# A change to a kernel

A Trainium2 kernel in Tile. Each change is traced through the code before it is run; then its result is given, and at the end why.

## The inputs

From the reference program:

~~~python
D_MODEL = 1024
BATCH = 1
SEQ = 256
DEPTH = 2
N_MIXERS = 2
N_MLA_LAYERS = (DEPTH + 1) // 2
N_DIL_LAYERS = DEPTH // 2
MLA_HEADS = 16
MLA_NOPE = 64
MLA_ROPE = 32
MLA_QK = MLA_NOPE + MLA_ROPE
MLA_V = 64
Q_LORA = 3 * D_MODEL // 8
KV_LORA = D_MODEL // 4
MLA_IN = Q_LORA + KV_LORA + MLA_ROPE
ROPE_THETA = 10000.0
Q_BLOCK = 128
DIL_GROUPS = ((128, 1), (512, 4), (2048, 16))
N_DIL_GROUPS = len(DIL_GROUPS)
DIL_HEADS = 16
DIL_HEAD_DIM = 64
DIL_IN = N_DIL_GROUPS * 3 * DIL_HEADS * DIL_HEAD_DIM
N_BUCKETS = 32
MAX_DISTANCE = 1024
D_FF = 4 * D_MODEL
N_MOD = 6
EPS = 1e-6
DEPTH_2 = 1
CHUNK = 64
MIX_WIDTH = D_MODEL
LRU_WIDTH = MIX_WIDTH // 2
LRU_BLOCKS = 8
LRU_BLOCK = LRU_WIDTH // LRU_BLOCKS
CONV_WIDTH = 4
LRU_C = 8.0
ATT_WIDTH = MIX_WIDTH - LRU_WIDTH
ATT_HEADS = 8
ATT_HEAD_DIM = ATT_WIDTH // ATT_HEADS
LEFT_CHUNKS = 8
BAND_CHUNKS = LEFT_CHUNKS + 1
REL_CLIP = 128
MEM_LEN = 256
MEM_HEADS = 4
MEM_HEAD_DIM = D_MODEL // MEM_HEADS
PEER_HEADS = 8
N_KEYS = 128
def setup_inputs(seed=0):
    out = dict(first_inputs(seed))
    for name, value in second_inputs(seed + 1).items():
        if name != "x":
            out[name + "_2"] = value
    return out
def setup_inputs(seed=0):
    import zlib
    import numpy as np
    out = dict(_drawn_inputs(seed))
    spreads = {}
    factors = {'norm_mix': 4.784,
     'mla_g_qa': 8.0,
     'mla_g_kva': 3.97,
     'mla_g_q': 8.0,
     'mla_g_k': 8.0,
     'dil_g_q': 8.0,
     'dil_g_k': 8.0,
     'rel_bias': 2.779,
     'conv_b_2': 2.688,
     'gate_a_b_2': 8.0,
     'gate_x_b_2': 8.0,
     'norm_grp_a_2': 3.547,
     'norm_grp_b_2': 3.643,
     'norm_cross_2': 8.0,
     'norm_mem_2': 8.0,
     'norm_ffn_2': 23.756,
     'norm_final_2': 7.937}
    for name, (base, spread) in spreads.items():
        noise = np.random.default_rng([zlib.crc32(name.encode()), seed]).standard_normal(out[name].shape)
        drawn = base * np.exp(spread * noise) if base else spread * noise
        out[name] = jnp.asarray(drawn.astype(out[name].dtype))
    for name, factor in factors.items():
        out[name] = (out[name] * factor).astype(out[name].dtype)
    return out
~~~

## The kernel

This version passes the check below. Parts that the changes do not touch are left out, as marked.

~~~python
import itertools
import math
from contextlib import ExitStack, nullcontext
import numpy as np
import concourse.bass as bass
import concourse.tile as tile
from concourse import mybir
from concourse._compat import with_exitstack
F32 = mybir.dt.float32
F32R = mybir.dt.float32r
BF = mybir.dt.bfloat16
F16 = mybir.dt.float16
# ... lines 13 to 17 left out
T = 256
D = 1024
# ... lines 20 to 35 left out
def _consts():
# ... lines 37 to 40 left out
    c["b64"] = b
# ... lines 42 to 84 left out
def layout(inp):
# ... lines 86 to 92 left out
    cols, off, n = {}, {}, 0
    for l in range(2):
        cols[f"ada_b{l}"] = _col(i["ada_b"][l])
        cols[f"norm_mix{l}"] = _col(i["norm_mix"][l])
        cols[f"norm_mlp{l}"] = _col(i["norm_mlp"][l])
    cols["g_qa"] = _col(i["mla_g_qa"][0])
    cols["g_kva"] = _col(i["mla_g_kva"][0])
    for s in "qk":
        g = i[f"mla_g_{s}"][0]
        cols[f"g_{s}n"] = np.tile(g[:64], 2)[:, None]
        cols[f"g_{s}r"] = np.tile(g[64:], 4)[:, None]
        cols[f"dg_{s}"] = np.tile(i[f"dil_g_{s}"][0], (1, 2)).T
    cols["norm_mix2"] = _col(i["norm_mix_2"][0])
    cols["conv_w"] = i["conv_w_2"][0].reshape(4, 4, 128).transpose(2, 0, 1).reshape(128, 16)
    for s in ("conv_b", "gate_a_b", "gate_x_b", "lru_lambda", "norm_grp_a", "norm_grp_b",
              "norm_cross", "norm_mem", "norm_ffn"):
        cols[s] = _col(i[s + "_2"][0])
    arr = list(cols.values())
    o["cols"] = np.concatenate(arr, axis=1)
# ... lines 112 to 176 left out
def _coloff():
    widths = [("ada_b0", 48), ("norm_mix0", 8), ("norm_mlp0", 8), ("ada_b1", 48), ("norm_mix1", 8),
              ("norm_mlp1", 8), ("g_qa", 3), ("g_kva", 2), ("g_qn", 1), ("g_qr", 1), ("dg_q", 3),
              ("g_kn", 1), ("g_kr", 1), ("dg_k", 3), ("norm_mix2", 8), ("conv_w", 16), ("conv_b", 4),
# ... lines 181 to 190 left out
def program(ctx: ExitStack, tc, I, out, co, stop=None):
# ... lines 192 to 201 left out
    tmp = pre.enter_context(pool("tmp"))
    K = cst.tile([128, CONST.shape[1]], F32, name="const")
    C = cst.tile([128, I["cols"].shape[1]], F32, name="cols")
    K2 = pk.tile([128, CONST2.shape[1]], F32, name="const2")
    ONES = {}
# ... lines 207 to 210 left out
    k2 = lambda n: ONES[n] if n in ONES else K2[:, COFF2[n][0]:COFF2[n][0] + COFF2[n][1]]
    cc = lambda n, j=0, w=1: C[:, co[n][0] + j:co[n][0] + j + w]
# ... lines 213 to 244 left out
    def lin(ps, w, X, m, kcs=1, p=None, aside=iter(())):
        if p is None:
            p = ps.tile([128, X[0].shape[2]], F32, name="acc")
        for c in range(kcs):
            H, L = slab(w[m * kcs + c])
            next(aside, None)
            for k in range(8):
                s = slice(128 * k, 128 * k + 128)
                kk = 8 * c + k
                mm3(p, (H[:, s], L[:, s]), (X[0][:, kk], X[1][:, kk]), kk == 0, kk == 8 * kcs - 1)
        return p
    def lin_tok(ps, w, X, emit, perm=None, kts=8, ns=2):
# ... lines 257 to 272 left out
    def rsqrt(r, p, tp=None, kept=lambda i: i):
        n, w = p.shape
        tp = tp or tmp
        h = tp.tile([128, w], F32, name="rs_h", bufs=2)[:n]
        t = tp.tile([128, w], F32, name="rs_t", bufs=2)[:n]
        nc.scalar.activation(h, p, AF.Ln, bias=kc("eps")[:n])
        nc.scalar.activation(h, h, AF.Exp, bias=kc("lnh")[:n], scale=-0.5)
        nc.scalar.activation(t, h, AF.Square, scale=2.0)
        kept(nc.vector.scalar_tensor_tensor(t, p, EPS, t, op0=OP.add, op1=OP.mult))
        kept(nc.vector.scalar_tensor_tensor(r, t, 3.0, h, op0=OP.subtract, op1=OP.mult, reverse0=True))
        return r
# ... lines 284 to 291 left out
    def rstd_of(ps, sqs, ones, n=None, r=None):
# ... lines 293 to 295 left out
        return rsqrt(tmp.tile([128, T], F32, name="rstd", bufs=2) if r is None else r, p)
    def square(v):
        sq = tmp.tile([128, T], F32, name="sq", bufs=3)
        nc.scalar.activation(sq, v, AF.Square)
        return sq
    def sums(tiles, n):
        acc = tmp.tile([128, T], F32, name="ssq", bufs=2)
        nc.scalar.activation(acc, tiles(0), AF.Square)
        for k in range(1, n - 1):
            nc.gpsimd.tensor_tensor(acc, acc, square(tiles(k)), op=OP.add)
        return acc, square(tiles(n - 1))
    def pair(w=T):
        return [act.tile([128, 8, w], F32R, name="h" + s) for s in "HL"]
    def split(X, k, v, view=lambda v: v):
# ... lines 310 to 312 left out
    def normed(tiles, n, r, g, X, k0=0, shift=None):
        for k in range(n):
            h = tmp.tile([128, T], F32, name="hn", bufs=3)
            nc.vector.scalar_tensor_tensor(h, tiles(k), g(k), r, op0=OP.mult, op1=OP.mult)
            if shift is not None:
                h2 = tmp.tile([128, T], F32, name="hs", bufs=3)
                nc.scalar.activation(h2, h, AF.Identity, bias=shift(k))
                h = h2
            split(X, k0 + k, h)
        return X
    xt = lambda k: x[:, k]
    xsq = []
    def x_squares(m):
        if m == 0:
            xsq[:] = [tmp.tile([128, T], F32, name="ssq", bufs=2)]
            nc.scalar.activation(xsq[0], x[:, 0], AF.Square)
        elif m < 7:
            nc.gpsimd.tensor_tensor(xsq[0], xsq[0], square(x[:, m]), op=OP.add)
        else:
            xsq.append(square(x[:, 7]))
# ... lines 333 to 336 left out
    def shifts(l, half, X, k=0, n=8):
        c = 24 * half + k
        v = MOD[l][:, c:c + n, None].to_broadcast([128, n, 2])
        split([p[:, k:k + n, T:].rearrange("p a b -> p () a b") for p in X], 0, v)
    def residual(ps, w, X, gate=None, kcs=1, aside=iter(()), nxt=None):
        for m in range(8):
            p = lin(ps, w, X, m, kcs, aside=aside)
# ... lines 344 to 348 left out
            if nxt is not None:
                gained(nxt[0], m, nxt[1](m))
    def x_rstd(pn, cols=True, r=None):
        r = rstd_of(pn, xsq, k2("o1024"), r=r)
        return (r, columns(pn, r)) if cols else r
    def columns(pn, r):
        rc = tmp.tile([128, 2], F32, name="rc", bufs=2)
# ... lines 356 to 364 left out
    def evict(o, p):
        alt[0] += 1
        if alt[0] % 2:
            nc.scalar.activation(o, p, AF.Copy)
        else:
            nc.vector.tensor_copy(o, p)
    cond = ada_pool.tile([128, 1024], F32, name="cond")
    MOD = [pk.tile([128, 48], F32, name=f"mod{l}") for l in range(2)]
    GA = [pk.tile([128, 16], F32, name=f"ga{l}") for l in range(2)]
    def silu_c(mp, ps):
# ... lines 375 to 383 left out
        for n in range(2):
# ... lines 385 to 387 left out
            evict(cond[:, 512 * n:512 * n + 512], p.rearrange("p a b -> p (a b)"))
    def ada_tile(l, j, pool_too=False, tp=None, bufs=2, behind=False):
        raw = (tp or ada_pool).tile([128, 1024], F32, name="araw", bufs=bufs)
        (late if behind else dma)(raw, I["adaT"][l, j])
        if pool_too:
            nc.gpsimd.tensor_tensor(raw, raw, cond, op=OP.mult)
            nc.scalar.activation(raw, raw, AF.Copy, accum_out=MOD[l][:, j:j + 1])
            return
        nc.vector.tensor_tensor_reduce(raw, raw, cond, scale=1.0, scalar=0.0, op0=OP.mult, op1=OP.add,
                                       accum_out=MOD[l][:, j:j + 1])
    def ada_end(l, part):
        s = slice(8 * part, 8 * part + 8)
        nc.vector.tensor_add(MOD[l][:, s], MOD[l][:, s], cc(f"ada_b{l}", 8 * part, 8))
        if part % 3 == 1:
            n = ("norm_mix", "norm_mlp")[part // 3]
            o = slice(8 * (part // 3), 8 * (part // 3) + 8)
            nc.vector.scalar_tensor_tensor(GA[l][:, o], MOD[l][:, s], 1.0, cc(f"{n}{l}", 0, 8),
                                           op0=OP.add, op1=OP.mult)
    def ada_part(l, parts, pool_of=2, *where):
        for part in parts:
            for j in range(8 * part, 8 * part + 8):
                ada_tile(l, j, j % pool_of == 0, *where)
            ada_end(l, part)
    def ada_steps(l, parts, pool_of=2):
        for part in parts:
            for j in range(8 * part, 8 * part + 8):
                ada_tile(l, j, j % pool_of == 0, behind=True)
                if j % 8 == 7:
                    ada_end(l, part)
                yield
    def mod_normed(l, half):
        with pool("psn", space=PS) as pn:
            r = rstd_of(pn, xsq, k2("o1024"))
        return normed(xt, 8, r, lambda k: GA[l][:, 8 * half + k:8 * half + k + 1], pair(),
                      shift=lambda k: MOD[l][:, 24 * half + k:24 * half + k + 1])
    def gate_col(l, half):
        return lambda m: MOD[l][:, 24 * half + 16 + m:24 * half + 17 + m]
    def shifted(l, half):
        X = pair(T + 2)
        shifts(l, half, X)
        return X, lambda k: GA[l][:, 8 * half + k:8 * half + k + 1]
    def joined(o, p, r, f):
        t = tmp.tile([128, T], F32, name="hn", bufs=3)
        c = tmp.tile([128, 1], F32, name="sh", bufs=4)
        nc.vector.tensor_mul(t, p[:, :T], r)
        nc.scalar.activation(c, p[:, T:T + 1], AF.Copy)
        nc.scalar.activation(o, t, f, bias=c)
        return o
    def mlp(l, X, aside=iter(()), g=None):
        with pool("mlp") as mp, pool("psm", 4, space=PS) as ps:
            hid = [mp.tile([128, 32, T], F32R, name="hid" + s, bufs=1) for s in "HL"]
            def up(m, p):
                v = joined(tmp.tile([128, T], F32, name="hs", bufs=3), p, r, AF.Relu)
                nc.gpsimd.tensor_tensor(v, v, v, op=OP.mult)
                split(hid, m, v)
            pend = []
            for m in range(32):
                pend.append((m, lin(ps, I[f"w1_{l}"], X, m)))
                if m == 0:
                    r = x_rstd(ps, cols=False)
                if m > 0:
# ... lines 449 to 455 stand in the diff
        PT = ps.tile([128, 2, T], F32, name=tag, bufs=bufs)
        pt = mp.tile([128, 2, T], F32, name="pt", bufs=2)
        for b, t in blocks:
            nc.tensor.transpose(PT[:, b, 128 * t:128 * t + 128], P[:, t, 128 * b:128 * b + 128], ident)
        if (1, 0) in blocks:
            nc.scalar.activation(pt, PT, AF.Copy)
        else:
            nc.scalar.activation(pt[:, 0], PT[:, 0], AF.Copy)
            nc.scalar.activation(pt[:, 1, 128:], PT[:, 1, 128:], AF.Copy)
        return pt
    def add_max(o, a, b, mx):
        nc.vector.tensor_tensor_reduce(o, a, b, scale=1.0, scalar=-3.0e38, op0=OP.add, op1=OP.max, accum_out=mx)
    def merged(a, b):
        for x in a:
            yield
            next(b, None)
            yield
        yield from b
    opair = {}
    def attend(ps, mp, P, h, vcols, done, tag="PT", bufs=2):
        pt = transposed(ps, mp, P, tag=tag, bufs=bufs)
        i = h % 2
        if i == 0:
            opair[0] = ps.tile([128, T], F32, name="o", bufs=1)
        o = opair[0]
        for b in range(2):
            nc.tensor.matmul(o[64 * i:64 * i + 64], vcols(b), pt[:, b], start=b == 0, stop=b == 1)
        if i == 1:
            done(h // 2, o)
    def softmax(P, S, scale=None, cols=None):
        mx = tmp.tile([128, 2], F32, name="mx", bufs=4)
        ng = tmp.tile([128, 2], F32, name="ng", bufs=4)
        su = tmp.tile([128, 2], F32, name="sums", bufs=4)
        nc.vector.reduce_max(mx, S, axis=AX.X)
        if cols is None:
            nc.vector.tensor_scalar(ng, mx, -scale, None, op0=OP.mult)
        else:
            nc.vector.tensor_mul(ng, mx, cols[1])
        for b in range(2):
            nc.scalar.activation(P[:, b], S[:, b], AF.Exp, bias=ng[:, b:b + 1],
                                 scale=scale if cols is None else cols[0][:, b:b + 1],
                                 accum_out=su[:, b:b + 1])
        nc.vector.reciprocal(su, su)
        for b in range(2):
            nc.vector.tensor_scalar(P[:, b], P[:, b], su[:, b:b + 1], None, op0=OP.mult)
    def halves(v, w, p=None):
        n = v.shape[0]
        H, L = (p.tile([n, w], F32R, name="r8" + s, bufs=2) if p else tmp.tile([128, w], F32R, name="hn" if s == "H" else "hs", bufs=3)[:n]
# ... lines 504 to 511 left out
    def rope_tables(start):
# ... lines 513 to 518 left out
        for nm, quarter in (("sin", 0.0), ("cos", 0.25)):
            kf = tmp.tile([128, T], F32, name="hn", bufs=3)
# ... lines 521 to 538 left out
    def mla(sin, cos, X, r):
        with pool("mla") as mp:
# ... lines 541 to 543 left out
            with pool("mlap") as lp, pool("psacc", 5, space=PS) as pa, pool("psss", space=PS) as ps:
                def rope(o, a, b):
                    t1 = tmp.tile([128, T], F32, name="hn", bufs=3)
                    t2 = tmp.tile([128, T], F32, name="hs", bufs=3)
# ... lines 548 to 555 left out
                def aside(n):
# ... lines 557 to 564 left out
                for m in (3, 4, 0, 1, 2):
                    aside(PL[0])
                    joined(lat[:, m], lin(pa, w, X, m), r, AF.Identity)
                    if m == 4:
                        rl = rstd_of(pa, [square(lat[:, 3]), square(lat[:, 4])], k2("o256"))
                        normed(lambda k: lat[:, 3 + k], 2, rl, lambda k: cc("g_kva", k), XK)
                pr = [joined(lp.tile([128, T], F32, name="rotn", bufs=4), lin(pa, w, X, m), r, AF.Identity) for m in (5, 6)]
                rope(kr, *pr)
                rl = rstd_of(pa, [square(lat[:, k]) for k in range(3)], k2("o384"))
                normed(lambda k: lat[:, k], 3, rl, lambda k: cc("g_qa", k), XQ)
                have = {}
                def tile_of(w, X, kts, m):
                    p = pa.tile([128, T], F32, name="acc")
# ... lines 578 to 584 left out
                def head_rstd(ss):
                    return halves(rsqrt(tmp.tile([128, T], F32, name="rstd", bufs=2)[:8], ss), T, lp)
                def norm_heads(o, raw, rop, r8, g, half):
                    t = [lp.tile([128, T], F32, name="rotn", bufs=4) for _ in range(2)]
                    h = 8 * half
                    for j in range(2):
                        b = pa.tile([128, T], F32, name="acc")
                        spread(b, 8 + j, r8)
                        nc.vector.scalar_tensor_tensor(t[j], rop[(2 * half + j) % len(rop)], cc(f"g_{g}r"), b,
# ... lines 594 to 596 left out
                    for m in range(4):
                        b = pa.tile([128, T], F32, name="acc")
                        spread(b, m, r8)
                        v = raw[:, 4 * half + m]
                        nc.vector.scalar_tensor_tensor(v, v, cc(f"g_{g}n"), b, op0=OP.mult, op1=OP.mult)
# ... lines 602 to 614 left out
                for m in range(8):
# ... lines 616 to 619 left out
                    sums_of(kss[-1], k2("indn")[:, 16 * (m % 4):16 * (m % 4) + 8], square(p), m % 4 == 0, False)
                    if m % 4 == 3:
                        sums_of(kss[-1], k2("one")[:32, :8], ksq[:32], False, True)
# ... lines 623 to 627 left out
                def project_q(j):
                    if j % 2 == 0:
                        qss.append(ps.tile([8, T], F32, name="ss", bufs=2))
                    for i in range(2):
# ... lines 632 to 634 left out
                        sums_of(qss[-1], k2("indn")[:, 16 * (m % 4):16 * (m % 4) + 8], square(p), m % 4 == 0, False)
                    pr = tile_of(I["w_qb"], XQ, 3, 4 * j + 2)
                    rope(rot[:, j], pr, tile_of(I["w_qb"], XQ, 3, 4 * j + 3))
                    sums_of(qss[-1], k2("indr")[:, 16 * (j % 2):16 * (j % 2) + 8], square(rot[:, j]), False, j % 2 == 1)
                def project_v(n):
                    lin_tok(pa, I["w_kvv"][n:n + 1], XK, lambda t, _, p: evict(V[:, t, 512 * n:512 * n + 512], p), kts=2, ns=1)
# ... lines 641 to 643 left out
                aside(PL[1])
                norm_heads(KK, kraw, [kr], kr8[0], "k", 0)
                project_q(1)
                aside(PL[2])
# ... lines 648 to 652 left out
                aside(PL[3])
                norm_heads(Q, qraw, rots, qr8[0], "q", 0)
                aside(PL[4])
# ... lines 656 to 662 left out
                for h in range(16 + 2):
                    if h < 16:
                        S = pa.tile([128, 2, T], F32, name="acc")
# ... lines 666 to 670 left out
                    aside(PL[5])
                    if h > 1:
                        i = h - 2
                        pt = transposed(pa, lp, Ps.pop(i), tag="acc", bufs=5)
# ... lines 675 to 682 left out
                nxt = shifted(0, 1)
                residual(pa, I["w_mla_o"], O, gate_col(0, 0), nxt=nxt)
        return nxt[0]
# ... lines 686 to 688 left out
    def t5():
        with pool("t5", side="right") as mp, pool("pst5", space=PS, side="right") as ps:
# ... lines 691 to 702 left out
            tH = mp.tile([128, 192], F32R, name="tH")
            tL = mp.tile([128, 192], F32R, name="tL")
            nc.scalar.activation(tH, tf, AF.Copy)
            nc.vector.tensor_sub(tL, tf, tH)
            bd = [dram.tile([128, w], BF, name=f"buck_d{g}") for g, w in enumerate(WB)]
            for s, (c0, w) in enumerate(((0, 192), (192, 192), (384, 128), (512, 128))):
                pk = mp.tile([128, 192], I32, name="pk")[:, :w]
                late(pk, I["posk"][:, c0:c0 + w])
                fk = []
                for j, p in enumerate(parts):
                    f = half(pk, *p, "k")
                    fk.append(mp.tile([128, 192], F32, name=f"d{j}")[:, :w])
                    nc.vector.tensor_scalar(fk[j], f, fq[j][:, s:s + 1], None, op0=OP.subtract)
                rel, b = fk
                nc.vector.scalar_tensor_tensor(rel, rel, 65536.0, b, op0=OP.mult, op1=OP.add)
                nc.vector.tensor_scalar(b, rel, 0.0, -16.0, op0=OP.is_le, op1=OP.mult)
                nc.vector.scalar_tensor_tensor(rel, rel, -1.0, rel, op0=OP.mult, op1=OP.max)
                for th in TH:
                    nc.vector.scalar_tensor_tensor(b, rel, float(th), b, op0=OP.is_ge, op1=OP.add)
                if s < 2:
                    win = mp.tile([128, 192], F32, name="win")
                    late(win, I["window"][:, c0:c0 + w])
                    nc.vector.tensor_mul(b, b, win)
                bb = mp.tile([128, 192], BF, name="bb")[:, :w]
                nc.vector.tensor_scalar(bb, b, 16.0, None, op0=OP.add)
                g = s // 2
                dma(bd[g][:, w * (s % 2):w * (s % 2) + w], bb)
                yield
            for g, w in enumerate(WB):
                M = 4 * NH[g]
                CH = 1024
                for c in range(0, 32 * w, CH):
                    br = mp.tile([128, CH], BF, name="br", bufs=2)
                    dma(br, bass.AP(tensor=bd[g].tensor, offset=bd[g].offset + c, ap=[[32 * w, 4], [0, 32], [1, CH]]))
                    oh = mp.tile([128, CH], F32R, name="oh", bufs=1)
                    nc.vector.tensor_scalar(oh, br, kc("bid"), None, op0=OP.is_equal)
                    ob = mp.tile([128, CH], F32, name="ob", bufs=2)[:M]
                    tc0 = 64 * g
                    for n in range(0, CH, 512):
                        p = ps.tile([128, 512], F32, name="t5acc", bufs=2)[:M]
                        nc.tensor.matmul(p, tH[:, tc0:tc0 + M], oh[:, n:n + 512], start=True, stop=False)
                        nc.tensor.matmul(p, tL[:, tc0:tc0 + M], oh[:, n:n + 512], start=False, stop=True)
                        evict(ob[:, n:n + 512], p)
# ... lines 746 to 754 stand in the diff
            og = {}
            ST = mp.tile([128, 3, 2, 2, 16], F32, name="ST")
            S0 = mp.tile([128, 2, 2, 16], F32, name="S0")
            st_ = lambda g: ST[:, g] if g else S0
            at = lambda u: (u % 3, u // 3)
            Pz = [mp.tile([128, 2, T], F32, name=f"Pz{i}") for i in range(5)]
            for p in Pz:
                nc.gpsimd.memset(p[:, 0, 192:], 0.0)
                nc.gpsimd.memset(p[:, 1, :64], 0.0)
            def by(g):
                def pm(v, t=None):
                    v = v.rearrange("p (t i) -> p t i" if g == 0 else "p (i t) -> p t i", t=2)
                    return v if t is None else v[:, t]
                return pm
            Vs, qk = {}, {}
            def project(u, s):
                g, j = at(u)
                if j % 4 == 0 and s == "q":
# ... lines 773 to 786 stand in the diff
                pm = by(g)
                w = 192 if g == 0 else 128
                q, k = qk.pop((u, "q")), qk.pop((u, "k"))
                for h in (2 * j, 2 * j + 1):
                    if h % 2 == 0:
                        bsrc = bias_d[min(g, 1)][16 * max(g - 1, 0):16 * max(g - 1, 0) + 16]
                        B = mp.tile([128, 2, 2, w], F32, name="B" if g else "B0", bufs=4 if g else 2)
                        for t in range(2):
                            dma(B[:, t], bsrc[h:h + 2].rearrange("h q (t k) -> q t h k", t=2)[:, t])
                            if g:
                                nc.gpsimd.tensor_tensor(B[:, t], B[:, t], k2(f"m{g}")[:, None, :].to_broadcast([128, 2, 128]),
                                                        op=OP.add)
                    bh = B[:, :, h % 2]
                    rows = slice(64 * (h % 2), 64 * (h % 2) + 64)
                    S = ps.tile([128, 2, w], F32, name="S", bufs=3)
                    for t in range(2):
                        kt = k[rows, 64 * t:64 * t + 192] if g == 0 else pm(k[rows], t)
                        nc.tensor.matmul(S[:, t], pm(q[rows], t), kt, start=True, stop=True)
                    sb = mp.tile([128, 2, 192], F32, name="sb", bufs=2)[:, :, :w]
                    for t in range(2):
                        add_max(sb[:, t], S[:, t], bh[:, t], st_(g)[:, t, 0, h:h + 1])
                    ng = tmp.tile([128, 2], F32, name="ng", bufs=4)
                    nc.vector.tensor_scalar(ng, st_(g)[:, :, 0, h], -1.0, None, op0=OP.mult)
                    P = Pz[(2 * u + h % 2) % 5]
                    for t in range(2):
                        o = P[:, t, 64 * t:64 * t + 192] if g == 0 else P[:, t, 64:192]
                        nc.scalar.activation(o, sb[:, t], AF.Exp, bias=ng[:, t:t + 1], accum_out=st_(g)[:, t, 1, h:h + 1])
            def values(u):
                g, j = at(u)
                pm = by(g)
                for h in (2 * j, 2 * j + 1):
                    vc = lambda b: Vs[g, h // 8][:, b, 64 * (h % 8):64 * (h % 8) + 64]
                    def done(j, o):
                        og[g, j] = mp.tile([128, T], F32, name=f"og{g}", bufs=5)
                        if g == 0:
                            evict(og[g, j].rearrange("p (t i) -> p i t", t=2), o.rearrange("p (i t) -> p i t", t=2))
                        else:
                            evict(og[g, j], o)
                    (attend if g == 0 else attend_diag)(ps, mp, Pz[(2 * u + h % 2) % 5], h, vc, done, "S", 3)
            wt = {}
            def weights(j):
                hs = slice(2 * j - 2, 2 * j + 2)
                p = ps.tile([128, 2, 2, 4], F32, name="S", bufs=3)
                for t in range(2):
                    for half in range(2):
                        nc.tensor.matmul(p[64 * half:64 * half + 64, t], k2("by2")[:, 64 * t:64 * t + 64], S0[:, half, :, hs],
# ... lines 833 to 852 left out
            def combine(j):
                w = wt.pop(j)
                for g in range(3):
                    b = pa.tile([128, T], F32, name="acc")
# ... lines 857 to 865 left out
            for u in range(24 + 3):
                next(aside, None)
                if u < 24:
                    for s in "qk":
# ... lines 870 to 874 left out
                if u == 24:
                    fill = memv(0, mp, pa, 1)
# ... lines 877 to 894 left out
            for _ in aside:
                pass
            nxt = shifted(1, 1)
            residual(pa, I["w_dil_o"], O, gate_col(1, 0), nxt=nxt)
        return nxt[0]
    def attend_diag(ps, mp, P, h, vcols, done, tag, bufs):
# ... lines 901 to 904 left out
        evict(pt, PT)
# ... lines 906 to 914 left out
    def mix2(X):
        with pool("mix2") as mp, pool("ps2", space=PS) as ps, pool("psacc", 4, space=PS) as pa:
# ... lines 917 to 922 left out
            lam = cc("lru_lambda", 0, 4)
# ... lines 924 to 941 left out
            nc.vector.tensor_scalar(nb[:, :4], cc("gate_a_b", 0, 4), -1.0, None, op0=OP.mult)
            nc.vector.tensor_scalar(nb[:, 4:], cc("gate_x_b", 0, 4), -1.0, None, op0=OP.mult)
# ... lines 944 to 947 left out
            rstd = []
            def value_proj():
                lin_tok(pa, I["w_v2"], X, lambda t, n, p: nc.scalar.activation(V[:, t], p, AF.Copy, scale=rstd[1][:, t:t + 1]), ns=1)
# ... lines 951 to 960 left out
            def conv(t):
                cw = lambda j: cc("conv_w", 4 * j + t)
                nc.vector.tensor_scalar(xc[:, t], xr[:, t, :T], cw(0), cc("conv_b", t), op0=OP.mult, op1=OP.add)
                for j in range(1, 4):
                    nc.vector.scalar_tensor_tensor(xc[:, t], xr[:, t, j:j + T], cw(j), xc[:, t], op0=OP.mult, op1=OP.add)
            def lru_gate(a):
                for t in range(4):
                    p = pa.tile([128, T], F32, name="acc")
# ... lines 969 to 995 left out
            qk, Ps = {}, {}
            def project(j):
                q, k = (mp.tile([128, T], F32, name=n, bufs=3) for n in ("q2", "k2"))
                nc.vector.tensor_mul(q, lin(pa, I["w_in2"], X, 8 + j), rstd[0])
                nc.vector.tensor_mul(k, lin(pa, I["w_in2"], X, 12 + j), r8)
                qk[j] = q, k
            def scores(j):
                q, k = qk.pop(j)
                for h in (2 * j, 2 * j + 1):
# ... lines 1005 to 1008 left out
                    mx = tmp.tile([128, 2], F32, name="mx", bufs=4)
                    ng = tmp.tile([128, 2], F32, name="ng", bufs=4)
                    su = tmp.tile([128, 2], F32, name="sums", bufs=4)
# ... lines 1012 to 1031 left out
            def group(v, g, k0):
                r = rstd_of(pa, [square(v[:, k]) for k in range(4)], k2("o512"))
                normed(lambda k: v[:, k], 4, r, lambda k: cc(g, k), Y, k0)
            r8 = mp.tile([128, T], F32, name="r8")
            ps_ = [lin(pa, I["w_in2"], X, m) for m in range(1)]
            rstd.append(x_rstd(pa, cols=False))
            ps_ += [lin(pa, I["w_in2"], X, m) for m in range(1, 3)]
            for m in range(4):
                p = ps_[m] if m < 3 else lin(pa, I["w_in2"], X, m)
                nc.vector.tensor_mul(xr[:, m, 3:], p, rstd[0])
                conv(m)
            rstd.append(columns(pa, rstd[0]))
            nc.vector.tensor_scalar(r8, rstd[0], 0.125, None, op0=OP.mult)
            Y = [mp.tile([128, 8, T], F32R, name="y2" + s) for s in "HL"]
            def gate_in(m):
                nc.vector.tensor_mul(gl[:, m], lin(pa, I["w_in2"], X, 4 + m), rstd[0])
            fill = []
            for step in ORDER:
                f = dict(g=gate_in, a=lru_gate, v=lambda _: value_proj(), l=lambda _: lru(), e=lambda _: lru_end(),
                         c=lambda _: lru_scan(), G=lambda _: group(ya, "norm_grp_a", 0), p=project, s=scores, o=values,
                         F=lambda _: fill.append(memv(1, mp, pa, 1)), f=lambda _: next(fill[0]))[step[0]]
                f(int(step[1:] or 0))
            group(yb, "norm_grp_b", 4)
            nxt = pair(), lambda k: cc("norm_cross", k)
            residual(pa, I["w_out2"], Y, nxt=nxt)
        return nxt[0]
# ... lines 1058 to 1061 left out
    def memk(start, between):
# ... lines 1063 to 1070 left out
        for k in range(8):
            g = cc("norm_mem", k)
            nc.scalar.activation(MN[0][:, k], mem[:, k], AF.Copy, scale=g)
            nc.vector.scalar_tensor_tensor(MN[1][:, k], mem[:, k], g, MN[0][:, k], op0=OP.mult, op1=OP.subtract)
            nc.tensor.matmul(p, k2("o1024"), square(mem[:, k]), start=k == 0, stop=k == 7)
        rsqrt(rm["row"], p)
        for m in range(8):
            p = lin(mem_ps, I["w_km"], MN, m)
# ... lines 1079 to 1087 left out
    def memv(n, mp, ps, bufs=2):
        pp = [ps.tile([128, 512], F32, name="acc") for _ in range(2)]
        for c in range(4):
            raw = mp.tile([128, 2, T], F32, name="mraw", bufs=bufs)
            dma(raw, I["memT"][:, 2 * c:2 * c + 2])
            X = [mp.tile([128, 2, T], F32R, name="m" + s, bufs=bufs) for s in "HL"]
            for j in range(2):
                g = cc("norm_mem", 2 * c + j)
# ... lines 1096 to 1108 left out
    def cross(X, nxt):
        with pool("cross") as mp, pool("psc", space=PS) as ps, pool("psacc", 4, space=PS) as pa:
# ... lines 1111 to 1116 left out
            def project(h):
                qs[h] = mp.tile([128, 2, T], F32, name="qm", bufs=2)
                for d in range(2):
                    evict(qs[h][:, d], lin(pa, I["w_qm"], X, 2 * h + d))
            def scores(h):
                if not sc:
                    rc = x_rstd(pa)[1]
                    for v in (1 / 16, -1 / 16):
                        sc.append(mp.tile([128, 2], F32, name=f"sc{len(sc)}"))
                        nc.vector.tensor_scalar(sc[-1], rc, v, None, op0=OP.mult)
                S = ps.tile([128, 2, T], F32, name="S", bufs=3)
                q = qs.pop(h)
                for t in range(2):
                    for d in range(2):
                        nc.tensor.matmul(S[:, t], q[:, d, 128 * t:128 * t + 128], km[:, 2 * h + d],
                                         start=d == 0, stop=d == 1)
                Ps[h] = mp.tile([128, 2, T], F32, name="P", bufs=3)
                softmax(Ps[h], S, cols=sc)
            def values(h):
                pt = transposed(ps, mp, Ps.pop(h), tag="S", bufs=3)
                for d in range(2):
                    j = 2 * h + d
                    o = ps.tile([128, T], F32, name="o", bufs=1)
                    for b in range(2):
                        nc.tensor.matmul(o, vm[:, b, 128 * j:128 * j + 128], pt[:, b], start=b == 0, stop=b == 1)
                    split(O, j, o)
            for h in range(6):
                if h < 4:
                    project(h)
                if 0 < h < 5:
                    scores(h - 1)
                if h > 1:
                    values(h - 2)
            residual(pa, I["w_om"], O, nxt=(nxt, lambda k: cc("norm_ffn", k)))
    def top16(v, val, idx, scr):
        nc.vector.max(val[:, :8], v)
        nc.vector.max_index(idx[:, :8], val[:, :8], v)
        nc.vector.match_replace(scr, val[:, :8], v, -3.0e38)
        nc.vector.max(val[:, 8:], scr)
        nc.vector.max_index(idx[:, 8:], val[:, 8:], scr)
    GH, TC = 32, 16
    LAST = 2
    AHEAD, STASH = 36, 84
    WID = [16 // (i + 1) for i in range(8)]
    OFF = [sum(WID[:i]) for i in range(9)]
    NC = OFF[8] + 8
    def peer(Xq, done):
        xtok = xpool.tile([128, 2, D], F32, name="xtok")
        r = xpool.tile([128, T], F32, name="rq")
        with pool("psn", 2, space=PS, side="right") as pn:
            x_rstd(pn, False, r)
            for t in range(2):
                for k in range(0, 8, 4):
# ... lines 1170 to 1176 stand in the diff
            iT = [mp.tile([128, T], F16 if j < 2 else F32, name=f"iT{j}") for j in range(3)]
            gp = [mp.tile([128, T], F16, name=f"gp{j}") for j in range(2)]
            iota = mp.tile([128, 128, TC], F16, name="iota")
            io = mp.tile([128, 128], F32, name="io")
            dma(io, I["iota"])
            nc.vector.tensor_copy(iota, io[:, :, None].to_broadcast([128, 128, TC]))
            spill = dram.tile([STASH - AHEAD, 128, T], F32, name="spill")
            ga = {}
            def up(n2):
                H, L = slab(I["uT"][n2])
                p = ps.tile([128, T], F32, name="acc")
                for k in range(8):
                    s = slice(128 * k, 128 * k + 128)
                    mm3(p, (H[:, s], L[:, s]), (X[0][:, k], X[1][:, k]), k == 0, k == 7)
                if AHEAD <= n2 < STASH:
                    a = mp.tile([128, T], F32, name="gs", bufs=2)
                else:
                    a = ga[n2] = mp.tile([128, T], F32, name="ga", bufs=AHEAD)
                nc.scalar.activation(a, p, AF.Gelu_apprx_tanh)
                if AHEAD <= n2 < STASH:
                    dma(spill[n2 - AHEAD], a)
            todo = iter(range(STASH))
            debt = [0.0]
            def fill(us):
                debt[0] += us
                while debt[0] > 0:
                    debt[0] -= 1.5
                    n2 = next(todo, None)
                    if n2 is not None:
                        up(n2)
            with pool("route") as rp, pool("psr", space=PS) as pr:
                sk = rp.tile([128, 16, 128], F32, name="sk")
                dma(sk, I["skT"].rearrange("p (a n) -> p a n", a=16))
                val = [rp.tile([128, 8, 2, 16], F32, name=f"val{t}") for t in range(2)]
                idx = [rp.tile([128, 8, 2, 16], U32, name=f"idx{t}") for t in range(2)]
                tops = [rp.tile([128, 8, 16], F32, name=f"tops{t}") for t in range(2)]
                posi = [rp.tile([128, 8, 16], U32, name=f"posi{t}") for t in range(2)]
                got = [[rp.tile([128, 128], F32, name=f"got{t}{j}") for j in range(3)] for t in range(2)]
                R = 4
                def candidates(t, h0):
                    c = rp.tile([128, R, NC], F32, name="cand", bufs=2)
                    v = val[t][:, h0:h0 + R]
                    for i in range(8):
                        nc.vector.tensor_tensor(c[:, :, OFF[i]:OFF[i + 1]], v[:, :, 0, i:i + 1].to_broadcast([128, R, WID[i]]),
# ... lines 1221 to 1227 left out
                def chosen(t, h0):
                    hs, n = slice(h0, h0 + R), 16 * R
                    cols = slice(16 * h0, 16 * h0 + n)
# ... lines 1231 to 1244 left out
                    for half, rk in enumerate((ra, rb)):
# ... lines 1246 to 1250 left out
                        nc.vector.reduce_sum(got[t][half][:, cols], eq, axis=AX.X)
# ... lines 1252 to 1270 left out
                for m in range(17):
                    if m < 16:
                        qs[m] = rp.tile([128, T], F32, name="q", bufs=2)
                        nc.scalar.activation(qs[m], lin(ps, I["w_query"], Xq, m), AF.Copy)
# ... lines 1275 to 1298 left out
            with pool("psv", space=PS) as pv:
                acc = [[pv.tile([128, 512], F32, name=f"v{t}{n}") for n in range(2)] for t in range(2)]
                with pool("gates") as gt:
# ... lines 1302 to 1333 left out
                    for n2 in range(128):
# ... lines 1335 to 1355 left out
                        nxt = n2 + AHEAD
                        if nxt < STASH:
                            ga[nxt] = mp.tile([128, T], F32, name="ga", bufs=AHEAD)
                            dma(ga[nxt], spill[nxt - AHEAD])
                        elif nxt < 128:
                            up(nxt)
                tables(LOGEXP)
                with pool("fin") as gt:
# ... lines 1364 to 1370 left out
                    def add(t, n):
                        xs = xtok[:, t, cs[n]]
# ... lines 1373 to 1375 left out
                    def gain(t):
                        kept(nc.vector.tensor_mul(ys[t][:, cs[0]], xtok[:, t, cs[0]], nf[:, cs[0]]))
                    def total(t):
                        kept(nc.vector.tensor_add(rs[t], ss[t][:, 0:1], ss[t][:, 1:2]))
                    def put(t, n):
                        kept(nc.vector.scalar_tensor_tensor(ys[t][:, cs[n]], xtok[:, t, cs[n]], rs[t], nf[:, cs[n]],
                                                            op0=OP.mult, op1=OP.mult))
                        dma(out[0, 128 * t:128 * t + 128, cs[n]], ys[t][:, cs[n]])
                    add(0, 0)
                    add(0, 1)
                    add(1, 0)
                    total(0)
                    gain(1)
                    add(1, 1)
                    rsqrt(rs[0], rs[0], gt, kept)
                    total(1)
                    put(0, 0)
                    put(0, 1)
                    rsqrt(rs[1], rs[1], gt, kept)
                    nc.scalar.activation(ys[1][:, cs[0]], ys[1][:, cs[0]], AF.Copy, scale=rs[1])
                    dma(out[0, 128:, cs[0]], ys[1][:, cs[0]])
                    put(1, 1)
    try:
        tables(LOGEXP)
        mem_stack = ExitStack()
        mem_pool = mem_stack.enter_context(pool("mem", side="right"))
        mem_ps = mem_stack.enter_context(pool("psmem", 4, space=PS, side="right"))
        with pool("start") as start:
            X = pair(T + 2)
            n = iter(range(8))
            def between():
                k = next(n)
                for j in (k, 8 + k):
                    ada_tile(0, j, j < 8, start, 8)
                    nc.vector.tensor_add(MOD[0][:, j:j + 1], MOD[0][:, j:j + 1], cc("ada_b0", j))
                nc.vector.scalar_tensor_tensor(GA[0][:, k:k + 1], MOD[0][:, 8 + k:9 + k], 1.0, cc("norm_mix0", k),
                                               op0=OP.add, op1=OP.mult)
            silu_c(start, mem_ps)
            dma(C, I["cols"])
            memk(start, between)
            dma(K2, I["const2"])
            dma(x, I["xT"])
            r = rstd_of(mem_ps, (square(x[:, k]) for k in range(8)), k2("o1024"), 8)
            for k in range(8):
                gained(X, k, GA[0][:, k:k + 1])
            shifts(0, 0, X)
            sin, cos = rope_tables(start)
            tables(LOGEXP)
            for j in range(3):
                kb = start.tile([128, 1024], F32, name="araw", bufs=8)[:16, :512]
                dma(kb, I["bconst"][:, 512 * j:512 * j + 512])
                nc.vector.tensor_copy(KB[:, 512 * j:512 * j + 512], kb)
# ... lines 1428 to 1438 stand in the diff
        check("mix2")
        xpool = ctx.enter_context(pool("xtok", side="right"))
        xq_stack = ExitStack()
        xq_pool = xq_stack.enter_context(pool("xq", side="right"))
        Xq = [xq_pool.tile([128, 8, T], F32R, name="xq" + s) for s in "HL"]
        cross(X, Xq)
        check("cross")
        peer(Xq, xq_stack.close)
    except Stop:
        pass
    if stop is not None:
        if stop == "cross": xq_stack.close()
        for t in range(2):
            with pool(f"fin{t}", space=PS) as ps:
                o = act.tile([128, 8, T], F32, name="hH").rearrange("p a b -> p (a b)")[:, :1024]
                for k in range(8):
                    p = ps.tile([128, 128], F32, name="p", bufs=2)
                    nc.tensor.transpose(p, x[:, k, 128 * t:128 * t + 128], ident)
                    nc.vector.tensor_copy(o[:, 128 * k:128 * k + 128], p)
                dma(out[0, 128 * t:128 * t + 128], o)
        ada.close()
        pre.close()
_OUT = (1, T, D)
def kernel(**inputs):
    import concourse.bacc as bacc
    from concourse.bass_utils import run_bass_kernel_spmd
    arrays, co = layout({k: np.asarray(v) for k, v in inputs.items()})
    nc = bacc.Bacc("TRN2", target_bir_lowering=False, num_devices=1)
    I = {k: nc.dram_tensor("in_" + k, a.shape, mybir.dt.from_np(a.dtype), kind="ExternalInput").ap()
         for k, a in arrays.items()}
    out = nc.dram_tensor("out_x", _OUT, F32, kind="ExternalOutput").ap()
    with tile.TileContext(nc, schedule_with_timeline_sim=True) as tc:
        program(tc, I, out, co)
    r = run_bass_kernel_spmd(nc, [{"in_" + k: a for k, a in arrays.items()}], core_ids=[0])
    return r.results[0]["out_x"]
~~~

## The check

Each version is built for the chip and then run in the instruction-level simulator with its race detector on. The run must end, and the outputs must be finite and agree with the reference within bounds. A version can fail by a data race, a semaphore race, a deadlock, NaN or inf, wrong values, a read of memory that it has not written, or a refusal by the build. The simulator fills memory that was never written with NaN and refuses most reads of bytes that still belong to an earlier tile. Tile gives a tile its slot at its first write; tiles of one tag take their slots in the order in which the code first writes them, while other ready work may be reordered; a deadlock over slots is found when the kernel is built. The race detector takes semaphore waits and drains, with what follows from them, as order. Queue order serves between TensorE's matmuls and transposes, except in the row-tile case below; on another engine it does not order a compute instruction's write after an earlier compute instruction's read, whatever the distance. It also counts as data races, when nothing orders them, two engines on one PSUM bank and 32-partition quadrant, reads included; two matmuls from different row tiles of one tiling mode into one bank and quadrant; and two Pool instructions in which different Q7 cores both read or both write the same 16 partitions, the cores being counted from each operand's start partition. A wait on an engine's compute instruction covers its earlier compute instructions. Most reads of SBUF or PSUM bytes last written under another tensor's name are refused, padding included.

## Change 1, to the kernel above

~~~diff
--- before.py
+++ after.py
@@ -449,7 +449,7 @@
                     up(*pend.pop(0))
                 next(aside, None)
             up(*pend.pop(0))
-            nxt = g and (pair(), g)
+            nxt = g and g()
             residual(ps, I[f"w2_{l}"], hid, gate_col(l, 1), 4, aside, nxt)
         return nxt and nxt[0]
     def transposed(ps, mp, P, blocks=((0, 0), (0, 1), (1, 0), (1, 1)), tag="PT", bufs=2):
@@ -746,9 +746,12 @@
                     o = bias_d[g]
                     dma(bass.AP(tensor=o.tensor, offset=o.offset + c, ap=[[32 * w, 4], [128 * w, NH[g]], [1, CH]]), ob)
                     yield
-    def dil(aside):
-        X = mod_normed(1, 0)
+    def dil(XS, aside):
         with pool("dil") as mp, pool("psd", space=PS) as ps, pool("psacc", 4, space=PS) as pa:
+            first = lin(pa, I["w_dq0"], XS, 0)
+            r = x_rstd(pa, cols=False)
+            qk0 = joined(mp.tile([128, T], F32, name="q0"), first, r, AF.Identity)
+            X = normed(xt, 8, r, lambda k: GA[1][:, k:k + 1], [v[:, :, :T] for v in XS], shift=lambda k: MOD[1][:, k:k + 1])
             gq = mp.tile([128, 3], F32, name="gq")
             nc.vector.tensor_scalar(gq, cc("dg_q", 0, 3), 0.125, None, op0=OP.mult)
             O = [mp.tile([128, 8, T], F32R, name="do" + s) for s in "HL"]
@@ -773,14 +776,16 @@
                     v = Vs[g, j // 4] = mp.tile([128, 2, 512], F32, name="dv", bufs=4)
                     lin_tok(pa, I[f"w_dv{g}"][j:j + 4], X, lambda t, n, p: evict(v[:, t], p), perm=by(g), ns=1)
                 p = pa.tile([128, 2, T], F32, name="acc")
+                if u == 0 and s == "q":
+                    return qk0, p[:, 1]
                 lin(pa, I[f"w_d{s}{g}"], X, j, p=p[:, 0])
-                return p
+                return p[:, 0], p[:, 1]
             def norm_qk(u, s, p):
-                nc.tensor.matmul(p[:, 1], k2("b64"), square(p[:, 0]), start=True, stop=True)
-                r = rsqrt(tmp.tile([128, T], F32, name="rstd", bufs=2), p[:, 1])
+                nc.tensor.matmul(p[1], k2("b64"), square(p[0]), start=True, stop=True)
+                r = rsqrt(tmp.tile([128, T], F32, name="rstd", bufs=2), p[1])
                 qk[u, s] = mp.tile([128, T], F32, name="d" + s, bufs=3)
                 g = u % 3
-                nc.vector.scalar_tensor_tensor(qk[u, s], p[:, 0], gq[:, g:g + 1] if s == "q" else cc("dg_k", g), r,
+                nc.vector.scalar_tensor_tensor(qk[u, s], p[0], gq[:, g:g + 1] if s == "q" else cc("dg_k", g), r,
                                                op0=OP.mult, op1=OP.mult)
             def scores(u):
                 g, j = at(u)
@@ -1170,7 +1175,7 @@
                     p = pn.tile([128, 512], F32, name="tr")
                     for j in range(4):
                         nc.tensor.transpose(p[:, 128 * j:128 * j + 128], x[:, k + j, 128 * t:128 * t + 128], ident)
-                    nc.vector.tensor_copy(xtok[:, t, 128 * k:128 * k + 512], p)
+                    evict(xtok[:, t, 128 * k:128 * k + 512], p)
         X = normed(xt, 8, r, lambda k: cc("norm_ffn", k), pair())
         pre.close()
         with pool("peer") as mp, pool("psp", 2, space=PS) as ps:
@@ -1428,11 +1433,11 @@
         mem_stack.close()
         X = mla(sin, cos, X, r)
         check("mix0")
-        mlp(0, X, itertools.chain(ada_steps(0, [5]), merged(t5(), ada_steps(1, range(2)))))
+        X = mlp(0, X, itertools.chain(ada_steps(0, [5]), merged(t5(), ada_steps(1, range(2)))), lambda: shifted(1, 0))
         check("mlp0")
-        X = dil(ada_steps(1, (2, 3, 4)))
+        X = dil(X, ada_steps(1, (2, 3, 4)))
         check("mix1")
-        X = mlp(1, X, ada_steps(1, [5]), g=lambda k: cc("norm_mix2", k))
+        X = mlp(1, X, ada_steps(1, [5]), g=lambda: (pair(), lambda k: cc("norm_mix2", k)))
         ada.close()
         check("mlp1")
         X = mix2(X)
~~~

### Trace

1. The diff, hunk by hunk.
 - `mlp`: `nxt = g and g()`; the new `X` pair and its gain function come from a callable, called after the up loop and before `residual`.
 - `dil(XS, aside)`: drops `mod_normed(1, 0)`. It opens its pools, runs `lin(pa, I["w_dq0"], XS, 0)` on the joined operand, then `x_rstd`, then `joined` into a new tile `q0` (1 KiB per partition), then `normed` into `XS[:, :, :T]`.
 - `project`/`norm_qk`: `p` becomes a pair of APs. For `u == 0`, `s == "q"` the first is `qk0`.
 - `peer`: a PSUM to SBUF copy goes through `evict`, alternating ScalarE and VectorE.
 - Top level: `mlp(0, ...)` gets `lambda: shifted(1, 0)`, `dil` takes the result, and `mlp(1, ...)` gets a lambda giving `(pair(), norm_mix2)`.

2. Hunk 1 with `mlp(1)`. `g()` returns `(pair(), lambda k: cc("norm_mix2", k))`, the same tuple as before, created at the same place. `cc` reads `C`, loaded at the start. This closes. `mlp` ends with `return nxt and nxt[0]`, so `X` is the pair in both calls.

3. Hunk 1 with `mlp(0)`. `shifted(1, 0)` executes `X = pair(T + 2)`, then `shifts(1, 0, X)`, which reads `MOD[1][:, 0:8]`. The returned gain is `GA[1][:, k:k + 1]` for k = 0..7. The writers of both are `ada_tile(1, j, ...)` and `ada_end(1, part)`. Those run inside the `aside` of this same `mlp`: `itertools.chain(ada_steps(0, [5]), merged(t5(), ada_steps(1, range(2))))`. Question: how far has this generator advanced at each read?

4. Rate of the generator. `ada_steps(0, [5])` yields 8 times, so calls 1 to 8 serve layer 0. From call 9 `merged` runs: `for x in a: yield; next(b, None); yield`. Odd merged calls advance `t5`, even ones advance `b = ada_steps(1, range(2))`. So b's step i runs at merged call 2i, total call 8 + 2i, as long as `t5` has yields left.

5. Yields of `t5`. The first loop has 4. In the second, `for c in range(0, 32 * w, CH)` ends each trip with `yield`. The values in `WB` are on a left-out line. The write `bd[g][:, w * (s % 2):w * (s % 2) + w]` with w = 192 and s = 1 reaches column 384, so `WB[0]` is at least 384; with w = 128 `WB[1]` is at least 256. That gives 12 + 8 = 20 trips, and 24 yields with the first loop. Sixteen b steps then all fall inside the alternation, the last at merged call 32, total call 40. Even reading the widths as 192 and 128 gives 14 yields, and the last b step at merged call 30, total call 38. Any further yield on a left-out line of `t5` would not make b faster.

6. Calls made by the up loop. `for m in range(32)` has `next(aside, None)` at loop level, once per m. Its `lin(ps, I[f"w1_{l}"], X, m)` takes the default empty aside. So exactly 32 calls are made before `nxt = g and g()`. Merged calls: 24, so b has done 12 steps: j = 0..11 of layer 1.

7. The shift read. `ada_steps` calls `ada_end(l, part)` at `j % 8 == 7`. Step 8 (j = 7) ran at total call 24, and `ada_end(1, 0)` finished `MOD[1][:, 0:8]`. `shifts(1, 0, X)` reads exactly `c = 0`, n = 8. These columns are written before the read in code order, and Tile tracks the dependency. This suspicion closes.

8. The gain read. `GA[1][:, 0:8]` is written only in `ada_end(1, 1)`, under `part % 3 == 1`, which is called by b's step 16 (j = 15), at total call 40 (38 on the narrow count). `residual(ps, I["w2_0"], hid, gate_col(0, 1), 4, aside, nxt)` goes m = 0: `lin(..., kcs=4, aside=aside)` runs `next(aside, None)` once per slab, c = 0..3, calls 33, 34, 35, 36. Call 34 is b's step 13 and call 36 is b's step 14 (j = 13). Then `gained(nxt[0], m, nxt[1](m))` with m = 0 takes `GA[1][:, 0:1]`. At that point `MOD[1]` columns 14 and 15 are not written and `ada_end(1, 1)` has not been traced.

9. Can something else have written `GA[1]` earlier? Printed writers of `GA[l]` are `ada_end` and the start code for `GA[0]`. Printed calls for layer 1 are `ada_steps(1, range(2))`, `ada_steps(1, (2, 3, 4))` and `ada_steps(1, [5])`. The mla asides are on left-out lines; since layer 1 parts 0 and 1 are generated here, nothing printed puts them there too. Lines 344 to 348 of `residual` and the body of `gained` are left out; the printed call passes the column at m = 0. In the start code the same helper is used as `gained(X, k, GA[0][:, k:k + 1])` right after `GA[0]` is made, then `X` is consumed, so it is used as an immediate write.

10. Middle and last trips. m = 1 makes calls 37..40; call 40 runs step 16 and `ada_end(1, 1)`, so `GA[1][:, 1:2]` is written before `gained` for m = 1. m = 7 is well past it. Only the m = 0 column is early. Tile derives read-after-write from the trace order, so the later write cannot serve the earlier read; it would at most be ordered after it. The m = 0 read therefore meets a tile with no writer, on every schedule.

11. `dil` hunk. `first` reads `XS` of width T + 2 = 258; accumulator `[128, 258]` F32 is 1032 B, inside one 2 KiB bank. `joined` uses `p[:, :T]` and `p[:, T:T + 1]`, both written by `lin`. `x_rstd` reads `xsq`, filled by `residual` if the left-out lines call `x_squares`, as the former `mod_normed` needed. `normed` overwrites `XS[:, :, :T]` after the matmuls of `first`; Tile orders that write after those reads. By then `GA[1]` and `MOD[1][:, 0:8]` are complete. `qk0` is a named tile with one write, kept until `norm_qk(0, "q", ...)`. For that trip only `p[:, 1]` is written and read.

12. `norm_qk`: `square(p[0])` reads SBUF for the first trip and PSUM later, both legal for ScalarE. The `scalar_tensor_tensor` takes at most one PSUM tensor input. This closes.

13. `peer`: `evict` on ScalarE reads PSUM and writes F32 to SBUF, legal by the Trainium skill's page on PSUM, where ScalarE may read any dtype. This closes.

14. Weighing. The PSUM and slot changes close. The one fault is in step 8: the gain column for m = 0 is taken at call 36 of the aside, while its writer comes at call 40. This holds on every schedule. The forecast is a read of `GA[1]` before anything has written it; NaN flowing onwards would be the same fault seen later.

Verdict before the run: it reads memory that it has not written, or goes out of bounds (chance of passing: 6 in 100).

### Result

The version read memory that it had not written, or went out of bounds.

~~~text
RuntimeError: Attempt to read data for sbuf tensor ga1_92 (id: 19) accessed memory that's uninitialized
~~~

## Trying a fix

Step 8 of the trace found this fault. The tensor `ga1_92` of the message is `GA[1]`; 92 and id 19 are labels only. Steps 12 to 15 of `ada_steps(1, range(2))` must be traced before the next pair's gain is used, without delaying `t5`.

~~~diff
--- before.py
+++ after.py
@@ -1434,5 +1434,10 @@
         X = mla(sin, cos, X, r)
         check("mix0")
-        X = mlp(0, X, itertools.chain(ada_steps(0, [5]), merged(t5(), ada_steps(1, range(2)))), lambda: shifted(1, 0))
+        first_parts = ada_steps(1, range(2))
+        def dil_operand():
+            for _ in first_parts:
+                pass
+            return shifted(1, 0)
+        X = mlp(0, X, itertools.chain(ada_steps(0, [5]), merged(t5(), first_parts)), dil_operand)
         check("mlp0")
         X = dil(X, ada_steps(1, (2, 3, 4)))
~~~

`mlp` calls `g` after 32 aside calls, and the drain then traces j = 12 to 15 and `ada_end(1, 1)` before `shifted` and the first `gained`. `merged` later meets an exhausted generator through `next(b, None)`, so `t5` keeps its calls. No tile is added; four `araw` tiles rotate through two slots. The remaining risk is a second fault in the new `dil` path, which the first one hid. Chance of passing: 88 in 100.

The patched version passed the check.

The run confirms that the four remaining steps, j = 12 to 15, traced before `shifted(1, 0)`, cure the fault; the version was not run on a chip. The new `dil` path passed with it, though no run tested that hunk alone. The patch keeps the whole change and gives up only the spreading of those steps among `residual`'s slabs. The try's "Steps 12 to 15" are j values; by the trace's count they are steps 13 to 16.

## Why change 1 failed

The deciding rule is how Tile tracks accesses: dependencies follow code order, so a later write cannot feed an earlier read. Before the change, `mod_normed(1, 0)` read the gain in `dil`, after all 64 aside calls of `mlp(0, ...)`.

A chip would be harmed too (not run): channels 0 to 127 of the joined operand would be scaled by whatever bytes lay there. That spoils `first` and hence `qk0`; the later `normed` rewrites `XS` for the other projections.

The trace in hindsight. Step 8 decided it, on the counts of steps 4 to 6, and these recompute. Step 5 rested on the left-out `WB`, but bounded it both ways. Steps 9 and 10 took `gained` as an immediate reader without its body; the message supports that and settles the doubt about an unseen earlier writer of that column. Step 11 leaned on left-out lines of `residual` for `xsq`; the patched version keeps that use and passed. Step 11 also calls `GA[1]` complete when `normed` reads it, but only its columns 0 to 7 are; `ada_end(1, 4)` writes columns 8 to 15 later, and this `normed` does not read them.

To carry over. When a consumer of generator-produced data moves earlier in the code, count the `next` calls before its first read and compare them with the step that finishes that data, for each tile separately (here gain and shift finish at different steps).
